# A change to a kernel

A Trainium2 kernel in Tile. Each change is traced through the code before it is run; then its result is given, and at the end why.

## The inputs

From the reference program:

~~~python
D_MODEL = 1024
BATCH = 1
SEQ = 512
DEPTH = 2
CTX_LEN = 256
GRID_W = 64
EPS = 1e-6
ROPE_BASE = 10000.0
Q_BLOCK = 128
f32 = jnp.float32
H_A = 4
DH_A = 64
DV_A = 2 * DH_A
A_W = H_A * DV_A
H_B = 4
DH_B = 128
B_W = H_B * DH_B
GDN_CHUNK = 64
CONV_K = 5
H_C = 8
DH_C = 128
WIN_R = 8
WIN_C = 16
MIX_ODD = H_C * DH_C
MIX_EVEN = A_W + B_W
EVEN_IN = 3 * A_W + 4 * B_W + 4 * H_B
EVEN_CUTS = [A_W, 2 * A_W, 3 * A_W, 3 * A_W + 3 * B_W, 3 * A_W + 4 * B_W]
FF_HIDDEN = ((8 * D_MODEL // 3 + 255) // 256) * 256
N_EVEN = (DEPTH + 1) // 2
N_ODD = DEPTH // 2
N_MIXERS = 3
PLE_DIM = 256
D_FF = 4 * D_MODEL
RMS_EPS = 1e-6
SC_WIDTH = 3
ATTN_HEAD_DIM = 128
ATTN_HEADS_PER_GROUP = D_MODEL // ATTN_HEAD_DIM
DILATED_PATTERNS = ((128, 1), (512, 4), (2048, 16))
N_ATTN_GROUPS = len(DILATED_PATTERNS)
ROPE_THETA = 500000.0
ROPE_DIM = ATTN_HEAD_DIM // 4
D_RNN = 1280
N_LRU_BLOCKS = 10
LRU_BLOCK = D_RNN // N_LRU_BLOCKS
LRU_CONV_WIDTH = 4
LRU_C = 8.0
_drawn_inputs = setup_inputs
def setup_inputs(seed=0):
    out = dict(first_inputs(seed))
    for name, value in second_inputs(seed + 1).items():
        if name != "x":
            out[name + "_2"] = value
    return out
def setup_inputs(seed=0):
    import zlib
    import numpy as np
    out = dict(_drawn_inputs(seed))
    spreads = {}
    factors = {'norm_mix': 7.424,
     'norm_ffn': 4.554,
     'diff_qk_gain': 8.0,
     'diff_lambda': 8.0,
     'diff_subln': 52.936,
     'gdn_norm': 8.0,
     'na_qk_gain': 8.0,
     'na_rpb': 64.0,
     'norm_ple_2': 200.0,
     'norm_mix_2': 7.492,
     'norm_mlp_2': 33.485,
     'p_2': 8.0,
     'attn_w_qkv_2': 3.185,
     'attn_w_o_2': 3.198,
     'ple_w_gate_2': 8.0,
     'ple_w_proj_2': 8.0}
    for name, (base, spread) in spreads.items():
        noise = np.random.default_rng([zlib.crc32(name.encode()), seed]).standard_normal(out[name].shape)
        drawn = base * np.exp(spread * noise) if base else spread * noise
        out[name] = __import__('jax').numpy.asarray(drawn.astype(out[name].dtype))
    for name, factor in factors.items():
        out[name] = (out[name] * factor).astype(out[name].dtype)
    return out
~~~

## The kernel

This version passes the check below. Parts that the changes do not touch are left out, as marked.

~~~python
from contextlib import ExitStack
import concourse.bass as bass
import concourse.tile as tile
from concourse import mybir
from concourse.masks import make_identity
F32 = mybir.dt.float32
FR = mybir.dt.float32r
I32 = mybir.dt.int32
AF = mybir.ActivationFunctionType
ALU = mybir.AluOpType
AX = mybir.AxisListType.X
P = 128
D = 1024
KT = 8
L = 512
C = 256
T = L + C
NTT = T // P
FF = 2816
EPS = 1e-6
LAM_INIT = 0.8 - 0.6
WST = 2
# ... lines 23 to 32 stand in the diff
RSQRT_BITS = 1597463007.0
TWO_PI = 6.283185307179586
PI_A = 6.28125
PI_B = 0.0019340515136718750
PI_C = 1.2556659146e-06
PI_LO = 3.1415925
def blk(w, k0, kt, c0, n):
# ... lines 40 to 43 left out
class Weights:
# ... lines 45 to 52 left out
    def load(self, i):
        b = self.b
        n = sum(kt * m for _, kt, m in self.desc[i][0])
        stage = b.wpool.tile([P, 2048], F32, tag="wst", name="wst", bufs=WST)
        off = 0
        for ap, kt, m in self.desc[i][0]:
            b.nc.sync.dma_start(stage[:, off : off + kt * m].rearrange("p (k n) -> p k n", k=kt), ap)
            off += kt * m
        self.loaded.append((stage, n))
    def split(self, i):
        b = self.b
        nc = b.nc
        stage, n = self.loaded[i]
        self.loaded[i] = None
        desc, raw = self.desc[i]
        if raw:
            ((_, kt, m),) = desc
            self.done.append(stage[:, :n].rearrange("p (k n) -> p k n", k=kt))
            return
        hi = b.wpool.tile([P, 2048], FR, tag="whi", name="whi", bufs=WSP)
        lo = b.wpool.tile([P, 2048], FR, tag="wlo", name="wlo", bufs=WSP)
        nc.scalar.copy(hi[:, :n], stage[:, :n])
        nc.vector.tensor_tensor(lo[:, :n], stage[:, :n], hi.bitcast(F32)[:, :n], ALU.subtract)
        views = []
        off = 0
        for ap, kt, m in desc:
            views.append(
                tuple(t[:, off : off + kt * m].rearrange("p (k n) -> p k n", k=kt) for t in (hi, lo))
            )
            off += kt * m
        self.done.append(views)
    def ahead(self):
        if self.hold:
            return
        while len(self.loaded) < min(len(self.desc), self.pos + WST + 1):
            self.load(len(self.loaded))
        while len(self.done) < min(len(self.desc), self.pos + WSP):
            if self.taken and not self.desc[len(self.done)][1]:
                break
            self.split(len(self.done))
    def get(self):
        self.ahead()
        v = self.done[self.pos]
        self.done[self.pos] = None
        self.pos += 1
        return v
class Builder:
    def __init__(self, ctx, tc, I, out):
        self.tc = tc
        self.nc = nc = tc.nc
        self.I = I
# ... lines 104 to 110 left out
        self.wpool = ctx.enter_context(tc.tile_pool(name="wpool", bufs=2))
        self.keep = ctx.enter_context(tc.tile_pool(name="keep", bufs=1))
# ... lines 113 to 118 left out
        self.ident = self.keep.tile([P, P], F32, name="ident")
# ... lines 120 to 130 left out
        self.steps.append((fn, [(bl, raw) for bl in blocks], lazy))
# ... lines 132 to 167 left out
    def cst(self, name, pack="consts"):
        o, n = OFF[pack][name]
        return self.packs[pack][:, o : o + n]
# ... lines 171 to 173 left out
    def t(self, n=1024):
        return self.tmp.tile([P, 1024], F32, tag="t", name="t", bufs=4)[:, :n]
    def x(self, k, c0, n):
        return self.XT[:, k, c0 : c0 + n] if c0 < L else self.XC[:, k, c0 - L : c0 - L + n]
    def evac(self, dst, src, scale=None):
# ... lines 179 to 188 left out
    def split(self, src, hi, lo):
        self.nc.scalar.copy(hi, src)
        self.nc.vector.tensor_tensor(lo, src, hi.bitcast(F32), ALU.subtract)
    def rsqrt(self, out, ms, scale=None, eps=None, root=None, tag="nw"):
# ... lines 193 to 207 left out
    def product(self, tiles, xh, xl, k0, kt, segs, outs, first=True, last=True):
# ... lines 209 to 219 left out
    def pair(self, tiles, xh, xl, k0=0, kt=KT, outs=None, first=True, last=True):
# ... lines 221 to 225 left out
    def full(self, tiles, xh, xl, k0=0, kt=KT, first=True, last=True):
# ... lines 227 to 251 left out
    def squares(self, k, c0, n, eng=None):
# ... lines 253 to 261 left out
        for c0, n in ((0, L), (L, C)):
# ... lines 263 to 280 left out
        def tile(k):
            t = self.t(n)
            for c0, m in segs:
                v = t[:, c0 : c0 + m]
                g, c = gain(k, c0 > 0), bias(k, c0 > 0)
                if grid and c0 == 0:
                    f = lambda a: a.rearrange("p (r c) -> p c r", c=64)
                    nc.vector.tensor_tensor(
                        v.rearrange("p (c r) -> p c r", r=8), f(self.x(k, c0, m)), f(rb[:, 0:L]), ALU.mult
                    )
                else:
                    nc.vector.tensor_tensor(v, self.x(k, c0, m), rb[:, c0 : c0 + m], ALU.mult)
                nc.scalar.activation(self.hh[:, k, c0 : c0 + m], v, AF.Identity, bias=c, scale=g)
                if k % 2:
                    nc.scalar.activation(v, v, AF.Identity, bias=c, scale=g)
                else:
                    nc.vector.tensor_scalar(v, v, g, c, ALU.mult, ALU.add)
            eng = nc.vector if k % 2 else nc.gpsimd
            eng.tensor_tensor(self.hl[:, k, :], t, self.hh[:, k, :].bitcast(F32), ALU.subtract)
# ... lines 300 to 303 left out
    def open_norm(self, gain):
# ... lines 305 to 307 left out
        self.next.append(self.nh.tile([P, L], F32, name="rb"))
        self.gain = gain
    def feed(self, k):
        nc = self.nc
        self.squares(k, 0, L)
        if self.gain is not None:
            g = self.vec(self.gain[0], self.gain[1] * KT + k)
            hi = self.next[0][:, k, :]
# ... lines 316 to 324 left out
        self.seen = 0
# ... lines 326 to 334 left out
    def later(self, use):
        nc = self.nc
        self.wait.append(use)
# ... lines 338 to 365 left out
        nc.scalar.activation(s, c, AF.Tanh, scale=0.5)
# ... lines 367 to 373 left out
        bufs = {"wst": WST, "whi": WSP, "wlo": WSP}
# ... lines 375 to 395 left out
    def ada_rows(self, v, part):
        nc = self.nc
        l, chunks, r, kk = part
        st, sp = r == kk == 0, r == len(chunks) - 1 and kk == 1
        if st:
            self.adaps = self.pa.tile([P, L], F32, tag="pa", name="pa") if hasattr(self, "pa") else self.ps()[:, 0:L]
        ps = self.adaps
        a = 128 * kk + 32 - 2 * r
        for k in range(4):
            nc.tensor.matmul(
                ps[32 * k : 32 * k + 32, :], self.c2[:, a + 32 * k : a + 32 * k + 32], v[:, k, :],
                start=st, stop=sp,
            )
        if not sp:
            return
        row = self.t(L)
        nc.scalar.copy(row, ps)
        for j in range(4):
            nc.tensor.matmul(
                ps[:, 32 * j : 32 * j + 32], row[:, j * P : (j + 1) * P], self.cst("sel", "fconsts"),
                start=True, stop=True,
            )
        for r, n in enumerate(chunks):
            nc.vector.tensor_tensor(
                self.M[:, l, 4 * n : 4 * n + 4, :],
                ps[:, 0:P].rearrange("p (j r) -> p j r", j=4)[:, :, 2 * r : 2 * r + 2],
                self.vec("ada_b", 48 * l + 4 * n, 4).unsqueeze(2).to_broadcast((P, 4, 2)), ALU.add,
            )
# ... lines 424 to 440 left out
    def mod_norm(self, l, grid=False, first=None):
        G = self.tmp.tile([P, KT, 2], F32, tag="G", name="G")
# ... lines 443 to 447 left out
    def norm_steps(self, l, grid=False, fill=()):
        parts = self.ada_parts(1, fill)
# ... lines 450 to 457 left out
    def open_mod(self, l, side):
        n = L if l else T
        self.enter("nm", nm=(1, None, side))
        parts = [self.nm.tile([P, KT, n + 2], FR, name=m) for m in ("nmh", "nml")]
# ... lines 462 to 464 left out
    def feed_mod(self, k, n):
        nc = self.nc
        hi, lo, _, G = self.feeds
        for z, (c0, m) in enumerate([(0, L)] + ([(L, C)] if n > L else [])):
# ... lines 469 to 475 left out
    def swiglu(self, l):
# ... lines 477 to 481 left out
        if n == T:
            segs, at = [(0, L), (L, C + 2)], [(0, L), (L, T + 2)]
            tokens = lambda a: a[:, 0:T]
            runs = [(lambda a: a[:, 0:L], T), (lambda a: a[:, L:T], T + 1)]
        else:
            segs, at = [(0, C), (C, C + 2)], [(0, C), (L, L + C + 2)]
            tokens = lambda a: a.rearrange("p (s n) -> p s n", n=a.shape[1] // 2)[:, :, 0:C]
            runs = [(tokens, L + C)]
        def product(tile):
            o = self.ps()
            hi, lo, _, _ = self.feeds
            self.product([tile], hi, lo, 0, KT, segs, [[o[:, a:e] for a, e in at]])
            return o
        parts = [(0, 8), (8, 7), (15, 7)]
        for q, (t0, nt) in enumerate(parts):
            def alloc():
                self.uh = self.hid.tile([P, 8, n], FR, tag="uh", name="uh")
                self.ul = self.hid.tile([P, 8, n], FR, tag="ul", name="ul")
            self.step(alloc)
            for i in range(nt):
                def up(v, i=i, start=q == 0 and i == 0):
# ... lines 503 to 542 left out
    def first(self, what):
# ... lines 544 to 550 left out
    def second(self, i):
        I = self.I
# ... lines 553 to 561 left out
        up, dn = I["mlp_w_up_2"][i], I["mlp_w_down_2"][i]
        for q in range(4):
            def alloc():
                self.uh = self.hid.tile([P, 8, L], FR, tag="uh", name="uh")
                self.ul = self.hid.tile([P, 8, L], FR, tag="ul", name="ul")
# ... lines 567 to 678 left out
def even_mixer(b):
# ... lines 680 to 685 left out
    def start():
        b.Y = b.dram.tile([KT, P, T], F32, name="Y")
        b.gate = b.dram.tile([P, NTT, 512], F32, name="gate")
        lv = b.cst("diff_lambda", "reps").rearrange("p (z n) -> p z n", z=4)
        pr = b.dt.tile([P, 2, 64], F32, name="lpr")
# ... lines 691 to 723 left out
    def qk(z):
        def consume(i, ps):
# ... lines 726 to 755 left out
            def turned():
                pt = b.ps()
                for m in range(8):
                    nc.tensor.transpose(pt[:, m * P : (m + 1) * P], o[:, m * P : (m + 1) * P], b.ident)
                dst = b.qkT[z][:, :, 256 * i : 256 * i + 256].rearrange("p h (t n) -> p t h n", t=2)
                src = pt.rearrange("p (t h n) -> p t h n", t=2, h=4)
# ... lines 762 to 776 left out
    scale = 64.0 ** -0.5
# ... lines 778 to 799 left out
    def mixed(u, st):
        e, z, n = st
        nc.vector.scalar_tensor_tensor(e[:, 0, :n], e[:, 1, :n], z[:, 1:2], e[:, 0, :n], ALU.mult, ALU.add)
        pt = b.ds.tile([P, 1024], F32, tag="dpt", name="pt")
# ... lines 804 to 827 left out
    def finished(h):
        pt = b.ds.tile([P, 1024], F32, tag="dpt", name="pt")
# ... lines 830 to 865 left out
        b.pa = b.ds
# ... lines 867 to 891 left out
    def gates2(g):
        pt = b.ps()
        for j in range(NTT):
            nc.tensor.transpose(pt[:, 16 * j : 16 * j + 16], g[0:16, j * P : (j + 1) * P], b.ident[0:16, 0:16])
        gt = pt[:, : 16 * NTT].rearrange("p (t c) -> p t c", c=16)
# ... lines 897 to 902 left out
        nc.scalar.activation(e, e, AF.Exp, scale=-1.0)
# ... lines 904 to 918 left out
    def gates3():
        z = b.la
        pg = b.ps()
# ... lines 922 to 935 left out
    def conv(i, ps):
        xp = b.t(776)
        for c0, n in ((0, 2), (514, 4), (774, 2)):
# ... lines 939 to 948 left out
        else:
            dst = b.t(T)
# ... lines 951 to 953 left out
        def turned():
            pt = b.ps()
            for c in range(NTT):
                nc.tensor.transpose(pt[:, c * P : (c + 1) * P], dst[:, c * P : (c + 1) * P], b.ident)
            b.evac(b.vt[:, :, (i - 8) * P : (i - 7) * P], pt[:, :T].rearrange("p (t n) -> p t n", n=P))
# ... lines 959 to 972 left out
    b.scope_step("gc", gc=(1, None))
    b.scope_step("gs1", pss=(4, SP), gr=(1, None))
    fill = b.ada_parts(0, range(4, 12)) + (b.ada_parts(1, ADA_GDN) if b.two else [])
    b.step(lambda get: delta(b, get, fill), *[b.ada_block(f) for f in fill], raw=True, lazy=True)
# ... lines 977 to 980 left out
    def load():
        b.hh = b.hp.tile([P, 7, T], FR, tag="hh", name="hh")
        b.hl = b.hp.tile([P, 7, T], FR, tag="hl", name="hl")
        for _ in b.last_scan:
            pass
        for k in range(7):
# ... lines 987 to 990 left out
            b.split(y, b.hh[:, k, :], b.hl[:, k, :])
# ... lines 992 to 995 left out
    for k in ((0, 4), (1, 5), (2, 6)):
        def first(v, k=k):
            for j in range(2):
                add(b.full(v[j : j + 1], b.hh, b.hl, 0, 7)[0], k[j])
        b.step(first, tuple(blk(wo, 0, 7, i * P, P) for i in k))
    def last(wl, v):
        tiles = cols(wl)
        for k in (3, 7):
            (o,) = b.full(v[k // 4 : k // 4 + 1], b.hh, b.hl, 0, 7, last=False)
            b.product([tiles[k]], *b.yl, 0, 1, [(0, L), (L, C)], [[o[:, 0:L], o[:, L:T]]], first=False)
# ... lines 1006 to 1010 left out
    b.leave_step("gc")
    b.leave_step("gd")
    b.step(lambda: b.open_mod(0, "left"))
    b.step(last, (blk(wo, 7, 1, 0, D),), tuple(blk(wo, 0, 7, i * P, P) for i in (3, 7)))
    b.leave_step("mo")
    b.leave_step("gs")
    b.step(lambda: delattr(b, "pa"))
    b.step(lambda: b.open_ps("b"))
def delta(b, get, fill):
# ... lines 1020 to 1035 stand in the diff
        H.update(kT=kT, qT=qT)
        st = b.gc.tile([P, 10, NTT], F32, tag="st", name="st", bufs=2)
        ssk, H["ssq"], ik, rk = (st[:, i, :] for i in range(4))
        ktm = b.gr.tile([P, NTT, P], F32, tag="ktm", name="ktm")
        for src, ss in ((kT, ssk), (qT, H["ssq"])):
            for c0, c1 in halves:
                pt = ps1()
                for c in range(c0, c1):
                    nc.tensor.transpose(pt[:, at(c, c0)], src[c], b.ident)
                sq = three(b.t(3 * P))
                nc.scalar.activation(sq, three(pt), AF.Square)
                nc.vector.tensor_reduce(ss[:, c0:c1], sq, AX, ALU.add)
                if src is kT:
                    nc.scalar.copy(ktm[:, c0:c1], three(pt))
            yield
# ... lines 1051 to 1057 stand in the diff
        for d in range(2):
            f = b.gr.tile([P, NTT, P], F32, tag="F", name="F", bufs=2)
# ... lines 1060 to 1069 stand in the diff
                        f[:, c], pg[:, at(c, c0)], AF.Relu, bias=b.G[:, d, c, h : h + 1], scale=-1.0
                    )
                last = three(pg)[:, :, (P - 1) * (1 - d)]
                nc.vector.tensor_tensor(kgs[:, c0:c1], last, b.G[:, d, c0:c1, h], ALU.subtract)
                nc.scalar.activation(gl[:, d, c0:c1], last, AF.Exp)
            nc.scalar.activation(f, f, AF.Exp, scale=-1.0)
            nc.scalar.activation(kgs, kgs, AF.Exp)
# ... lines 1077 to 1181 stand in the diff
        oa = six(b.acc)
        seen = set()
        S = [b.gc.tile([P, P], F32, tag=f"S{d}", name="S") for d in range(2)]
        for s in range(6):
            at_ = [order[d][s] for d in range(2)]
            pa, z, y, t = [None] * 2, [None] * 2, [None] * 2, [None] * 2
            for d, c in enumerate(at_):
                pa[d] = psc()
                if s:
                    nc.tensor.matmul(pa[d][:, 0:P], H["kT"][c], S[d], start=True, stop=True)
                    nc.tensor.matmul(pa[d][:, P : 2 * P], H["qT"][c], S[d], start=True, stop=True)
                    z[d] = b.gc.tile([P, P], F32, tag="zy", name="z", bufs=4)
                    nc.vector.scalar_tensor_tensor(
                        z[d], pa[d][:, 0:P], b.neG[:, d, c, h : h + 1], H["v"][:, c, :], ALU.mult, ALU.add
# ... lines 1196 to 1211 stand in the diff
                nc.tensor.matmul(pc[:, 0:P], H["A"][:, d, c], y[d], start=True, stop=True)
                if s == 0:
                    nc.scalar.copy(S[d], pc[:, P : 2 * P])
                    nc.scalar.activation(oa[:, c], pc[:, 0:P], AF.Copy, scale=-1.0)
                else:
                    if s < 5:
                        nc.vector.scalar_tensor_tensor(
                            S[d], S[d], H["gl"][:, d, c : c + 1], pc[:, P : 2 * P], ALU.mult, ALU.add
                        )
                    nc.vector.tensor_tensor(oa[:, c], t[d], pc[:, 0:P], ALU.subtract)
            seen.update(at_)
            yield
        gt = six(b.t(T))
        nc.sync.dma_start(gt, b.gate[:, :, h * P : (h + 1) * P])
        o = b.acc
        sq = b.t(T)
        nc.scalar.activation(sq, o, AF.Square)
        r = b.tmp.tile([P, 8], F32, tag="rs", name="rs")[:, :NTT]
        nc.vector.tensor_reduce(r, six(sq), AX, ALU.add)
        w_ = b.tmp.tile([P, 8], F32, tag="rs2", name="rs2")[:, :NTT]
# ... lines 1232 to 1238 stand in the diff
        for c0, c1 in halves:
            pt = psc()
            for c in range(c0, c1):
                nc.tensor.transpose(pt[:, at(c, c0)], o[:, c * P : (c + 1) * P], b.ident)
            b.evac(y2[:, c0 * P : c1 * P], pt[:, : 3 * P], b.vec("gdn_norm"))
        if h < 3:
            nc.sync.dma_start(b.Y[4 + h], y2)
        else:
            b.yl = [b.tmp.tile([P, 1024], FR, tag="t", name="yl", bufs=4)[:, :T].unsqueeze(1) for _ in range(2)]
            b.split(y2, b.yl[0][:, 0], b.yl[1][:, 0])
            if b.dbg is not None:
                nc.sync.dma_start(b.dbg[0, 7], y2)
        for r in (h, 4 + h):
            nc.sync.dma_start(b.XT[:, r, :], b.rest[:, r, 0:L])
# ... lines 1253 to 1272 stand in the diff
    w = b.I["odd_w_in"][0]
    wo = b.I["odd_w_out"][0]
    nc = b.nc
    scale = float(P) ** -0.5
    win = [0, 64, 192, 256]
    b.leave_step("ps_b")
    b.scope_step("nps", pa=(1, SP), att=(1, SP))
    b.scope_step("om", hp=(1, None, "right"))
    b.norm_steps(1, True, ADA_NA if b.two else ())
    def start():
# ... lines 1283 to 1287 left out
        nc.vector.tensor_scalar(b.gq, b.vec("na_qk_gain", 0), scale, None, ALU.mult)
    b.step(start)
    flip, unflip = b.cst("flip", "fconsts"), b.cst("unflip", "fconsts")
    kT, qT, V, Vs, B = {}, {}, {}, {}, {}
    def bias(p):
# ... lines 1293 to 1295 left out
        for x in range(8):
            src = bass.AP(tensor=r.tensor, offset=r.offset + (8 * x + 2 * p) * 8 * 63, ap=[[1, 16], [63, 16], [1, 48]])
            nc.scalar.dma_start(al[16 * x : 16 * x + 16], src)
        m = b.cst("namask", "fconsts").rearrange("p (v c) -> p v c", v=3)
        for v in range(3):
            nc.gpsimd.tensor_tensor(
                B[p][:, v].rearrange("p h r c -> p (h r) c"), al[:, :, 16 - 8 * v : 48 - 8 * v],
                m[:, v, :].unsqueeze(1).to_broadcast((P, 16, 32)), ALU.add,
            )
    def columns(view, groups, consume):
        ((wh, wl),) = view
        for t0, nt in groups:
            ps = b.ps()
            for js in ((0, 2), (1, 3)) if nt == 4 else ((0,), (1,)):
                for k in range(KT):
                    for j in js:
                        o = ps[:, 256 * j : 256 * j + 256]
                        at = slice((t0 + j) * P, (t0 + j + 1) * P)
                        nc.tensor.matmul(o, b.hh[:, k, at], wh[:, k, :], start=k == 0, stop=False)
                        nc.tensor.matmul(o, b.hh[:, k, at], wl[:, k, :], start=False, stop=False)
                        nc.tensor.matmul(o, b.hl[:, k, at], wh[:, k, :], start=False, stop=k == KT - 1)
                b.drain()
            consume(t0, nt, ps)
    def normed(ps, nt, dst, perm, gain):
        n = 256 * nt
        x = b.t(n)
        nc.scalar.copy(x, ps[:, :n])
# ... lines 1323 to 1325 left out
        nc.vector.tensor_reduce(r, sq.rearrange("p (g n) -> p g n", n=P), AX, ALU.add)
        b.rsqrt(r, r, 1.0 / P, EPS)
        x3 = x.rearrange("p (g n) -> p g n", n=P)
        nc.vector.tensor_tensor(x3, x3, r.unsqueeze(2).to_broadcast((P, 2 * nt, P)), ALU.mult)
        def turned():
            pt = b.ps()
            for m in range(2 * nt):
                nc.tensor.transpose(pt[:, m * P : (m + 1) * P], x[:, m * P : (m + 1) * P], perm)
            src = pt[:, :n].rearrange("p (t h n) -> p h t n", t=nt, h=2)
            d = lambda h: dst(h).rearrange("p (t n) -> p t n", n=P)
            nc.scalar.activation(d(0), src[:, 0], AF.Copy, scale=gain)
            nc.vector.tensor_scalar(d(1), src[:, 1], gain, None, ALU.mult)
        b.defer(turned)
    ALL = ((0, 4), (4, 2))
    def project(p):
        def kfn(v):
            b.queue += [lambda: None] * (NOP0 if p == 0 else NOP1)
            bias(p)
            kT[p] = b.na.tile([P, 2, T], F32, tag="kT", name="kT", bufs=2)
# ... lines 1345 to 1359 left out
        def qfn(v):
            qT[p] = b.na.tile([P, 2, L], F32, tag="qT", name="qT", bufs=2)
# ... lines 1362 to 1382 left out
    def mixed(e):
        pt = b.att.tile([P, 512], F32, tag="apt", name="pt")
# ... lines 1385 to 1389 left out
    def values(p, h, t, pT):
        if t == 0:
            b.po = b.pa.tile([P, L], F32, tag="pa", name="po")
# ... lines 1393 to 1403 left out
        src = b.po.rearrange("p (c r) -> p c r", r=8)
# ... lines 1405 to 1411 left out
        if p == 3:
            hi = rows(b.hh[:, k, :])
# ... lines 1414 to 1440 left out
    for i in range(0, KT, 2):
        def first(v, i=i):
# ... lines 1443 to 1447 left out
        tiles = cols(v)
# ... lines 1449 to 1494 left out
def dilated(b):
    nc = b.nc
    NB = (7, 4, 4)
    scale = float(P) ** -0.5
# ... lines 1499 to 1519 left out
        c0 = 4 * min(g, 1) + 2 * i
        return [b.rt[:, c0 + j : c0 + j + 1] for j in range(2)]
    def rotated(i, ps, g, ft):
# ... lines 1523 to 1538 left out
        def turned():
            pt = b.ps()
            for m in range(8):
                nc.tensor.transpose(pt[:, m * P : (m + 1) * P], x[:, m * P : (m + 1) * P], b.ident)
            src = pt.rearrange("p (t h n) -> p t h n", t=2, h=4)
# ... lines 1544 to 1591 left out
    def factors(hf):
# ... lines 1593 to 1597 left out
        for g in range(2):
# ... lines 1599 to 1605 left out
            wt = b.dil.tile([P, 4, 3, 4], F32, tag="fw", name="fw", bufs=2)
# ... lines 1607 to 1617 left out
    def values(hf):
# ... lines 1619 to 1625 left out
        E, V, fac = b.E, b.V, b.fac
# ... lines 1627 to 1634 left out
        def turned(h, g):
            n = NB[g]
            pt = b.ps()
# ... lines 1638 to 1670 left out
    for hf in range(2):
        def clear():
            b.E, b.st, b.fm, b.V = [], [], [], []
        b.step(clear)
        for g in range(3):
            for a in range(2):
                def qk(*views, g=g, a=a):
# ... lines 1678 to 1681 left out
                    b.fm.append(ft)
# ... lines 1683 to 1687 left out
        for g in range(3):
            def vfn(*views, g=g, hf=hf):
# ... lines 1690 to 1695 left out
                b.V.append(v)
# ... lines 1697 to 1716 left out
PACKS = {
    "vecs": [
        ("norm_mix", 16), ("norm_ffn", 16), ("norm_mix_2", 16), ("norm_mlp_2", 16), ("norm_ple_2", 16),
        ("norm_final_2", 8), ("sc_w_conv_2", 24), ("ada_b", 96), ("cc", 16), ("diff_subln", 1), ("gdn_norm", 1),
        ("na_qk_gain", 2), ("gdn_conv", 60),
    ],
    "reps": [("diff_qk_gain", 128), ("diff_lambda", 256)],
    "greps": [("gdn_a_log", 8), ("gdn_dt_bias", 8)],
    "consts": [
# ... lines 1726 to 1733 stand in the diff
    _o = 0
    OFF[_pack] = {}
    for _n, _w in _items:
        OFF[_pack][_n] = (_o, _w)
        _o += _w
def constants():
    import numpy as np
    NEG = np.float32(-1e30)
    c = {}
    c["invf"] = np.broadcast_to((500000.0 ** (-2.0 * np.arange(16) / 32)).astype(np.float32), (P, 16))
    q, k = np.arange(P)[:, None], np.arange(P)[None, :]
    c["cmask"] = np.where(k <= q, 0, NEG)
    c["g0mask"] = np.concatenate([np.where(k >= q, 0, NEG), c["cmask"]], 1)
    c["g2mask"] = np.where((k <= q) & (k % 4 == q % 4), 0, NEG)
    c["sel"] = (q % 32 == np.arange(32)[None]) * 1.0
    t = np.arange(L)
    inv = np.float32(10000.0) ** (-np.arange(16, dtype=np.float32) / np.float32(16))
    ang = np.concatenate([(t // 64)[:, None] * inv, (t % 64)[:, None] * inv], -1).astype(np.float32)
    tok = lambda a: a.reshape(4, P, 32).transpose(1, 0, 2).reshape(P, P)
    c["ropec"], c["ropes"] = tok(np.cos(ang)), tok(np.sin(ang))
    r, a = np.arange(P) // 16, np.arange(P) % 16
    f = np.zeros((P, P))
    f[(15 - a) * 8 + 7 - r, np.arange(P)] = 1
    c["flip"], c["unflip"] = f, f.T
    m = np.empty((P, 3, 32), np.float32)
    for v, (t0, k0) in enumerate(((0, 0), (16, 8), (48, 32))):
        qc = t0 + 15 - a[:, None]
        kc = k0 + np.arange(32)[None, :]
        s = np.clip(qc - 8, 0, 48)
        m[:, v] = np.where((kc >= s) & (kc < s + 16), 0, NEG)
    c["namask"] = m.reshape(P, 96)
    s, e = q, k
    c["bm"] = (s // 16 == e // 16) * 1.0
    c["dm"] = (q % 16 == np.arange(16)[None]) * 1.0
# ... lines 1768 to 1778 stand in the diff
    }
WEIGHTS = (
    "ada_w", "ffn_w_in", "ffn_w_out", "even_w_in", "even_w_out", "odd_w_in", "odd_w_out", "sc_w_in_2", "sc_w_out_2",
    "attn_w_qkv_2", "attn_w_o_2", "mlp_w_up_2", "mlp_w_down_2", "ple_w_gate_2", "ple_w_proj_2",
)
def layout(inputs):
    import numpy as np
    a = {n: np.ascontiguousarray(inputs[n]) for n in WEIGHTS}
    a["xT"] = np.ascontiguousarray(inputs["x"][0].T)
    a["ctxT"] = np.ascontiguousarray(inputs["ctx"][0].T)
    a["pT"] = np.ascontiguousarray(inputs["p_2"][:, 0].transpose(0, 2, 1))
    src = dict(inputs)
    src["cc"] = np.concatenate([np.asarray(inputs["c"]).reshape(-1), np.asarray(inputs["c_ctx"]).reshape(-1)])
    a["vecs"] = np.ascontiguousarray(
        np.concatenate([np.asarray(src[n]).reshape(-1, P).T for n, _ in PACKS["vecs"]], axis=1)
    )
    for pack in ("reps", "greps"):
        rep = np.concatenate([np.asarray(inputs[n]).reshape(-1) for n, _ in PACKS[pack]])
        a[pack] = np.ascontiguousarray(np.broadcast_to(rep, (P, rep.size)))
    a.update(constants())
    t = np.arange(L)
    order = np.stack([t, t.reshape(P, 4).T.reshape(-1)])
    a["pos"] = np.ascontiguousarray(inputs["positions_2"][0][order].reshape(8, P).T)
    rpb = np.pad(inputs["na_rpb"][0], ((0, 0), (0, 0), (16, 16)))
    a["rpbr"] = np.ascontiguousarray(np.stack([rpb[:, x : x + 8] for x in range(8)]))
    return a
def build(tc, I, out, parts=("1.0", "1.1", "2.0", "2.1"), dbg=None):
    with ExitStack() as ctx:
# ... lines 1807 to 1809 left out
        first = [p for p in parts if p[0] == "1"]
        second = [p for p in parts if p[0] == "2"]
        b.two = len(first) == 2
        if first:
            b.enter("first", fp=(1, None))
# ... lines 1815 to 1819 left out
            if first[0] == "1.0":
# ... lines 1821 to 1825 left out
            if first[0] == "1.0":
# ... lines 1827 to 1829 left out
            for p in first:
                b.first(p)
            if first[-1] == "1.0":
                b.step(b.xc.close)
            b.leave_step("first")
# ... lines 1835 to 1852 left out
def kernel(**inputs):
# ... lines 1854 to 1860 left out
    I = {
# ... lines 1862 to 1869 left out
~~~

## The check

Each version is built for the chip and then run in the instruction-level simulator with its race detector on. The run must end, and the outputs must be finite and agree with the reference within bounds. A version can fail by a data race, a semaphore race, a deadlock, NaN or inf, wrong values, a read of memory that it has not written, or a refusal by the build. The simulator fills memory that was never written with NaN and refuses most reads of bytes that still belong to an earlier tile. Tile gives a tile its slot at its first write; tiles of one tag take their slots in the order in which the code first writes them, while other ready work may be reordered; a deadlock over slots is found when the kernel is built. The race detector takes semaphore waits and drains, with what follows from them, as order. Queue order serves between TensorE's matmuls and transposes, except in the row-tile case below; on another engine it does not order a compute instruction's write after an earlier compute instruction's read, whatever the distance. It also counts as data races, when nothing orders them, two engines on one PSUM bank and 32-partition quadrant, reads included; two matmuls from different row tiles of one tiling mode into one bank and quadrant; and two Pool instructions in which different Q7 cores both read or both write the same 16 partitions, the cores being counted from each operand's start partition. A wait on an engine's compute instruction covers its earlier compute instructions. Most reads of SBUF or PSUM bytes last written under another tensor's name are refused, padding included.

## Change 1, to the kernel above

~~~diff
--- before.py
+++ after.py
@@ -23,10 +23,9 @@
 WSP = 2
 ADA_GDN = (0, 1, 2, 3, 6, 7, 8, 9, 10, 11)
 ADA_NA = (4, 5)
-GSLOT = 13
-GLAG = 2
-GADA = 8
-GM = 4
+GSLOT = 14
+GSOLVE = 19
+GADA = 6
 NOP0 = 7
 NOP1 = 6
 LATER = (0, 1, 1, 1, 0, 0)
@@ -1020,16 +1019,27 @@
     nc = b.nc
     order = [[4, 5, 0, 1, 2, 3], [5, 4, 3, 2, 1, 0]]
     six = lambda a: a.rearrange("p (t n) -> p t n", n=P)
-    bcn = lambda a: a.unsqueeze(2).to_broadcast((P, NTT, P))
     halves = ((0, 3), (3, 6))
     ps1 = lambda: b.pss.tile([P, 512], F32, tag="ps1", name="ps1")
     psc = lambda: b.psc.tile([P, 512], F32, tag="psc", name="psc")
     tri = [b.cst(f"tri{d}", "gconsts") for d in range(2)]
     bm, dm = (b.cst(n, "gconsts") for n in ("bm", "dm"))
-    dmc = dm.unsqueeze(1).to_broadcast((P, NTT, 16))
     at = lambda c, c0: slice((c - c0) * P, (c - c0 + 1) * P)
     three = lambda ps: six(ps[:, : 3 * P])
+    triple = lambda a: a.unsqueeze(1).to_broadcast((P, 3, P))
     heads = {}
+    idr = b.gk.tile([P, P], FR, name="idr")
+    nc.vector.tensor_copy(idr, b.ident)
+    off = [b.gk.tile([P, P], FR, name=f"off{d}") for d in range(2)]
+    for d in range(2):
+        nc.vector.tensor_scalar(off[d], tri[d], -1.0, 1e30, ALU.add, ALU.mult)
+    sel = b.wpool.tile([P, 2048], FR, tag="wlo", name="rowsel", bufs=WSP).rearrange("p (j n) -> p j n", j=16)
+    nc.vector.tensor_tensor(
+        sel, bm.unsqueeze(1).to_broadcast((P, 16, P)), dm.unsqueeze(2).to_broadcast((P, 16, P)), ALU.mult
+    )
+    u32 = b.wpool.tile([P, 2048], F32, tag="wlo", name="u32", bufs=WSP)[:, : 2 * T]
+    nc.vector.memset(u32, 0.0)
+    u32 = u32.rearrange("p (d c n) -> p d c n", d=2, n=P)
     def common(h):
         H = heads[h] = {}
         kT, qT = ([b.x(r, c * P, P) for c in range(NTT)] for r in (4 + h, h))
@@ -1051,7 +1061,8 @@
         b.rsqrt(ik, ssk, 1.0, EPS, rk)
         nc.vector.tensor_tensor(ik, ik, ik, ALU.mult)
         v = H["v"] = b.vt[:, :, h * P : (h + 1) * P]
-        nc.gpsimd.tensor_tensor(v, v, bcn(rk), ALU.mult)
+        for c in range(NTT):
+            nc.scalar.activation(v[:, c], v[:, c], AF.Copy, scale=rk[:, c : c + 1])
         gl = H["gl"] = b.gc.tile([P, 2, NTT], F32, tag="gl", name="gl", bufs=2)
         kg = H["kg"] = b.gc.tile([P, 2, NTT, P], F32, tag="kg", name="kg", bufs=2)
         F = []
@@ -1060,10 +1071,11 @@
             kap, kgs = st[:, 4 + 2 * d, :], st[:, 5 + 2 * d, :]
             for c0, c1 in halves:
                 pg = ps1()
+                nc.tensor.matmul(three(pg), idr, triple(off[d]), start=True, stop=False)
                 for c in range(c0, c1):
                     nc.tensor.matmul(
                         pg[:, at(c, c0)], b.la[:, c, 4 * d + h : 4 * d + h + 1].to_broadcast((P, P)), tri[d],
-                        start=True, stop=True,
+                        start=False, stop=c == c1 - 1,
                     )
                 for c in range(c0, c1):
                     nc.scalar.activation(
@@ -1077,105 +1089,143 @@
             nc.vector.tensor_tensor(kap, b.beta[:, :, 4 * d + h], ik, ALU.mult)
             nc.vector.tensor_tensor(kgs, kgs, kap, ALU.mult)
             nc.vector.tensor_scalar(kap, kap, -1.0, None, ALU.mult)
-            nc.vector.tensor_tensor(f, f, bcn(kap), ALU.mult)
-            nc.gpsimd.tensor_tensor(kg[:, d], ktm, bcn(kgs), ALU.mult)
+            for c in range(NTT):
+                nc.scalar.activation(f[:, c], f[:, c], AF.Copy, scale=kap[:, c : c + 1])
+            for c in range(NTT):
+                nc.scalar.activation(kg[:, d, c], ktm[:, c], AF.Copy, scale=kgs[:, c : c + 1])
             F.append(f)
             yield
-        U = H["U"] = [b.gr.tile([P, NTT, P], F32, tag=f"U{d}", name="U") for d in range(2)]
+        U = H["U"] = b.gr.tile([P, 2, NTT, P], F32, tag="U", name="U")
         A = H["A"] = b.gc.tile([P, 2, NTT, P], F32, tag="A", name="A", bufs=2)
-        for src, dst in ((kT, U), (qT, [A[:, 0], A[:, 1]])):
+        for src, dst in ((kT, U), (qT, A)):
             for c0, c1 in halves:
                 pk = ps1()
                 for c in range(c0, c1):
                     nc.tensor.matmul(pk[:, at(c, c0)], kT[c], src[c], start=True, stop=True)
                 for d in range(2):
-                    nc.vector.tensor_tensor(dst[d][:, c0:c1], three(pk), F[d][:, c0:c1], ALU.mult)
+                    nc.vector.tensor_tensor(dst[:, d, c0:c1], three(pk), F[d][:, c0:c1], ALU.mult)
                 yield
+        H["P"] = b.gc.tile([P, 2, NTT, P], F32, tag="Pm", name="Pm", bufs=2)
+        yield
+    def dirs(t, o0, o1, *dims):
+        return bass.AP(tensor=t.tensor, offset=t.offset + o0, ap=[t.ap[0], [o1 - o0, 2], *dims])
+    def solve(h):
+        U, Pm = heads[h]["U"], heads[h]["P"]
+        ud = b.gr.tile([P, 2, NTT, 32], F32, tag="ud", name="ud")
+        for a in range(0, P, 32):
+            nc.scalar.copy(ud[a : a + 32], U[a : a + 32, :, :, a : a + 32])
+        um = b.cst("um", "gconsts").rearrange("p (d n) -> p d n", d=2)
         for d in range(2):
-            nc.gpsimd.tensor_tensor(A[:, d], A[:, d], tri[d].unsqueeze(1).to_broadcast((P, NTT, P)), ALU.mult)
-        H["P"] = [b.gc.tile([P, NTT, P], F32, tag=f"Pm{d}", name="Pm", bufs=2) for d in range(2)]
+            nc.vector.tensor_tensor(
+                ud[:, d], ud[:, d], um[:, d].unsqueeze(1).to_broadcast((P, NTT, 32)), ALU.mult
+            )
+        uc = b.gr.tile([P, 2 * NTT, 16], F32, tag="uc", name="uc")
+        nc.vector.tensor_reduce(uc, ud.rearrange("p d c (k e) -> p (d c) e k", e=16), AX, ALU.add)
+        dmc = dm.unsqueeze(1).to_broadcast((P, 2 * NTT, 16))
+        nc.vector.tensor_tensor(uc, uc, dmc, ALU.add)
+        us = b.gr.tile([P, 2, 2 * NTT * 16], FR, tag="us", name="us")
+        uf = uc.rearrange("p c e -> p (c e)")
+        b.split(uf, us[:, 0], us[:, 1])
+        u16 = b.wpool.tile([P, 2048], F32, tag="whi", name="u16", bufs=WSP)[:, : 2 * T]
+        u16 = u16.rearrange("p (d c n) -> p d c n", d=2, n=P)
+        for d in range(2):
+            m = b.cst(f"lv{d}", "gconsts").unsqueeze(1).to_broadcast((P, NTT, P))
+            nc.vector.tensor_tensor(u16[:, d], U[:, d], m, ALU.mult)
+            for a in (0, 64):
+                j, e = (a, a + 32) if d == 0 else (a + 32, a)
+                nc.scalar.copy(u32[j : j + 32, d, :, e : e + 32], U[j : j + 32, d, :, e : e + 32])
         yield
-    def solve(h, d):
-        U, Pm = heads[h]["U"][d], heads[h]["P"][d]
-        um = six(b.t(T))
-        nc.vector.tensor_tensor(um, U, b.cst(f"um{d}", "gconsts").unsqueeze(1).to_broadcast((P, NTT, P)), ALU.mult)
-        uc = b.gr.tile([P, NTT, 16], F32, tag="uc", name="uc", bufs=2)
-        nc.vector.tensor_reduce(uc, um.rearrange("p c (k e) -> p c e k", e=16), AX, ALU.add)
-        nc.vector.tensor_tensor(uc, uc, dmc, ALU.add)
-        vj = b.gr.tile([P, 16, 96], F32, tag="vj", name="vj")
-        nc.vector.tensor_tensor(
-            vj, uc.rearrange("p c e -> p (c e)").unsqueeze(1).to_broadcast((P, 16, 96)),
-            dm.unsqueeze(2).to_broadcast((P, 16, 96)), ALU.mult,
-        )
-        vj = vj.rearrange("p j n -> p (j n)")
-        wt = [b.wpool.tile([P, 2048], F32, tag=t, name=t, bufs=WSP) for t in ("whi", "wlo")]
-        ul = [six(wt[i][:, o : o + T]) for i, o in ((0, 0), (1, 0), (1, T))]
-        for l in range(3):
-            m = b.cst(f"lv{1 - d}{l}", "gconsts").unsqueeze(1).to_broadcast((P, NTT, P))
-            nc.gpsimd.tensor_tensor(ul[l], U, m, ALU.mult)
+        n2 = 2 * NTT * 16
+        ub = b.gr.tile([P, 16 * n2], F32, tag="ub", name="ub")
+        for j in range(0, 16, 2):
+            pu = ps1()
+            for i in range(2):
+                o = pu[:, n2 * i : n2 * i + n2]
+                nc.tensor.matmul(o, sel[:, j + i], us[:, 0], start=True, stop=False)
+                nc.tensor.matmul(o, sel[:, j + i], us[:, 1], start=False, stop=True)
+            nc.scalar.copy(ub[:, n2 * j : n2 * j + 2 * n2], pu[:, : 2 * n2])
+            if j % 4 == 2:
+                yield
+        pc = b.gr.tile([P, n2], F32, tag="pc", name="pc")
+        nc.vector.tensor_copy(pc.rearrange("p (c e) -> p c e", e=16), dmc)
+        pr = b.gr.tile([P, n2], F32, tag="pr", name="pr", bufs=2)
+        for i in range(1, 16):
+            n, r = i + 1, 15 - i
+            p4 = pr[:, : 2 * NTT * n].rearrange("p (d c j) -> p d c j", d=2, j=n)
+            nc.vector.tensor_tensor(
+                p4, dirs(pc, 0, NTT * 16 + r, [16, NTT], [1, n]),
+                dirs(ub, i, r * n2 + NTT * 16 + r, [16, NTT], [n2, n]), ALU.mult,
+            )
+            nc.vector.tensor_reduce(dirs(pc, i, NTT * 16 + r, [16, NTT]), p4, AX, ALU.add)
+            if i in (4, 8, 12):
+                yield
+        pc4 = pc.rearrange("p (d c e) -> p d c e", d=2, e=16)
+        for d in range(2):
+            nc.vector.tensor_tensor(
+                Pm[:, d].rearrange("p c (k e) -> p c k e", e=16), pc4[:, d].unsqueeze(2).to_broadcast((P, NTT, 8, 16)),
+                bm.rearrange("p (k e) -> p k e", e=16).unsqueeze(1).to_broadcast((P, NTT, 8, 16)), ALU.mult,
+            )
         yield
-        ub = b.gr.tile([P, 16, NTT, 16], F32, tag=f"ub{d}", name="ub")
-        uf = ub.rearrange("p j c e -> p (j c e)")
-        for z in range(0, 1536, 512):
-            pu = ps1()
-            nc.tensor.matmul(pu, bm, vj[:, z : z + 512], start=True, stop=True)
-            nc.scalar.copy(uf[:, z : z + 512], pu)
-        yield
-        pc = b.gr.tile([P, NTT, 16], F32, tag="pc", name="pc", bufs=2)
-        nc.vector.tensor_copy(pc, dmc)
-        pr = b.gr.tile([P, 96], F32, tag="pr", name="pr", bufs=2)
-        for e in range(1, 16) if d == 0 else range(14, -1, -1):
-            js = slice(0, e + 1) if d == 0 else slice(e, 16)
-            n = js.stop - js.start
-            p3 = pr[:, : NTT * n].rearrange("p (c j) -> p c j", j=n)
-            nc.vector.tensor_tensor(p3, pc[:, :, js], ub[:, js, :, e].rearrange("p j c -> p c j"), ALU.mult)
-            nc.vector.tensor_reduce(pc[:, :, e], p3, AX, ALU.add)
-            if e in (5, 10):
-                yield
-        nc.vector.tensor_tensor(
-            Pm.rearrange("p c (k e) -> p c k e", e=16), pc.unsqueeze(2).to_broadcast((P, NTT, 8, 16)),
-            bm.rearrange("p (k e) -> p k e", e=16).unsqueeze(1).to_broadcast((P, NTT, 8, 16)), ALU.mult,
-        )
-        yield
-        Qm = b.gr.tile([P, NTT, P], F32, tag=f"Qm{d}", name="Qm")
-        for c0, c1 in halves:
+        Qm = b.gr.tile([P, 2, NTT, P], F32, tag="Qm", name="Qm")
+        parts = [(d, c0, c1) for d in range(2) for c0, c1 in halves]
+        for d, c0, c1 in parts:
             pt = ps1()
             for c in range(c0, c1):
-                nc.tensor.transpose(pt[:, at(c, c0)], Pm[:, c], b.ident)
-            nc.scalar.copy(Qm[:, c0:c1], three(pt))
+                nc.tensor.transpose(pt[:, at(c, c0)], Pm[:, d, c], b.ident)
+            nc.scalar.copy(Qm[:, d, c0:c1], three(pt))
         yield
-        for l in range(2):
-            vv = b.gr.tile([P, NTT, P], F32, tag="vv", name="vv", bufs=2)
-            for c0, c1 in halves:
+        H = P // 2
+        lo, hi = slice(0, H), slice(H, P)
+        ends = ((lo, hi), (hi, lo))
+        quarter = lambda a: a[:, : NTT * H].rearrange("p (c n) -> p c n", n=H)
+        for l, ul in enumerate((u16, u32)):
+            vv = b.gr.tile([P, 2, NTT, P], F32, tag="vv", name="vv")
+            for d, c0, c1 in parts:
                 pv = ps1()
+                nc.tensor.matmul(three(pv), idr, triple(idr), start=True, stop=False)
                 for c in range(c0, c1):
-                    nc.tensor.matmul(pv[:, at(c, c0)], ul[l][:, c], Qm[:, c], start=True, stop=True)
-                nc.scalar.copy(vv[:, c0:c1], three(pv))
+                    nc.tensor.matmul(
+                        pv[:, at(c, c0)], ul[:, d, c], Qm[:, d, c], start=False, stop=c == c1 - 1
+                    )
+                nc.scalar.copy(vv[:, d, c0:c1], three(pv))
+                if (d, c0) == (0, 3):
+                    yield
             yield
-            for c0, c1 in halves:
-                pe = ps1()
-                for c in range(c0, c1):
-                    nc.tensor.matmul(pe[:, at(c, c0)], Pm[:, c], vv[:, c], start=True, stop=True)
+            for d, c0, c1 in parts:
+                if l == 0:
+                    pe = ps1()
+                    for c in range(c0, c1):
+                        nc.tensor.matmul(pe[:, at(c, c0)], Pm[:, d, c], vv[:, d, c], start=True, stop=True)
+                elif c0 == 0:
+                    J = ends[d][0]
+                    pe = quarter(ps1())
+                    for c in range(NTT):
+                        nc.tensor.matmul(pe[J, c], Pm[J, d, c, J], vv[J, d, c, J], start=True, stop=True)
                 pd = ps1()
                 for c in range(c0, c1):
-                    nc.tensor.matmul(pd[:, at(c, c0)], vv[:, c], Pm[:, c], start=True, stop=True)
-                nc.vector.tensor_tensor(Qm[:, c0:c1], three(pe), Qm[:, c0:c1], ALU.add)
-                nc.vector.tensor_tensor(Pm[:, c0:c1], three(pd), Pm[:, c0:c1], ALU.add)
+                    nc.tensor.matmul(pd[:, at(c, c0)], vv[:, d, c], Pm[:, d, c], start=True, stop=True)
+                if l == 0:
+                    nc.scalar.copy(Qm[:, d, c0:c1], three(pe))
+                elif c0 == 0:
+                    nc.scalar.copy(Qm[J, d, :, J], pe[J])
+                nc.vector.tensor_copy(Pm[:, d, c0:c1], three(pd))
+                if (d, c0) == (0, 3):
+                    yield
             yield
-        H = P // 2
-        lo, hi = slice(0, H), slice(H, P)
-        J, E = (lo, hi) if d == 0 else (hi, lo)
-        quarter = lambda a: a[:, : NTT * H].rearrange("p (c n) -> p c n", n=H)
-        vv = b.gr.tile([P, NTT, P], F32, tag="vv", name="vv", bufs=2)
-        pv = quarter(ps1())
-        for c in range(NTT):
-            nc.tensor.matmul(pv[E, c], ul[2][:, c, E], Qm[:, c, J], start=True, stop=True)
-        nc.scalar.copy(vv[E, :, 0:H], pv[E])
+        vv = b.gr.tile([P, 2, NTT, P], F32, tag="vv", name="vv")
+        for d in range(2):
+            J, E = ends[d]
+            pv = quarter(ps1())
+            for c in range(NTT):
+                nc.tensor.matmul(pv[E, c], U[J, d, c, E], Qm[J, d, c, J], start=True, stop=True)
+            nc.scalar.copy(vv[E, d, :, 0:H], pv[E])
         yield
-        pd = quarter(ps1())
-        for c in range(NTT):
-            nc.tensor.matmul(pd[J, c], vv[E, c, 0:H], Pm[E, c, E], start=True, stop=True)
-        nc.vector.tensor_tensor(Pm[J, :, E], pd[J], Pm[J, :, E], ALU.add)
+        for d in range(2):
+            J, E = ends[d]
+            pd = quarter(ps1())
+            for c in range(NTT):
+                nc.tensor.matmul(pd[J, c], vv[E, d, c, 0:H], Pm[E, d, c, E], start=True, stop=True)
+            nc.scalar.copy(Pm[J, d, :, E], pd[J])
         yield
     def scan(h):
         H = heads[h]
@@ -1196,16 +1246,16 @@
                     )
                     t[d] = b.gc.tile([P, P], F32, tag="qs", name="qs", bufs=2)
                     nc.scalar.activation(t[d], pa[d][:, P : 2 * P], AF.Copy, scale=b.eG[:, d, c, h : h + 1])
-                    if c in seen:
-                        nc.gpsimd.tensor_tensor(t[d], t[d], oa[:, c], ALU.add)
                 else:
                     z[d] = H["v"][:, c, :]
             for d, c in enumerate(at_):
                 pu = pa[d][:, 2 * P : 3 * P]
-                nc.tensor.matmul(pu, H["P"][d][:, c], z[d], start=True, stop=True)
+                nc.tensor.matmul(pu, H["P"][:, d, c], z[d], start=True, stop=True)
                 y[d] = b.gc.tile([P, P], F32, tag="zy", name="y", bufs=4)
                 nc.scalar.copy(y[d], pu)
             for d, c in enumerate(at_):
+                if c in seen:
+                    nc.vector.tensor_tensor(t[d], t[d], oa[:, c], ALU.add)
                 pc = psc()
                 if s < 5:
                     nc.tensor.matmul(pc[:, P : 2 * P], H["kg"][:, d, c], y[d], start=True, stop=True)
@@ -1232,7 +1282,8 @@
         nc.vector.tensor_scalar(w_, H["ssq"], EPS, 4.0 * P * EPS, ALU.add, ALU.mult)
         nc.vector.scalar_tensor_tensor(r, r, 4.0 / P, w_, ALU.mult, ALU.add)
         b.rsqrt(r, r, tag="nws")
-        nc.gpsimd.tensor_tensor(gt, gt, bcn(r), ALU.mult)
+        for c in range(NTT):
+            nc.scalar.activation(gt[:, c], gt[:, c], AF.Copy, scale=r[:, c : c + 1])
         yield
         nc.vector.tensor_tensor(six(o), six(o), gt, ALU.mult)
         y2 = b.t(T)
@@ -1253,20 +1304,23 @@
             nc.sync.dma_start(b.XC[:, r, :], b.rest[:, r, L:T])
     work = []
     for h in range(4):
-        work += [(GSLOT * h, common(h)), (GSLOT * h + 9, solve(h, 0)), (GSLOT * h + 9 + GLAG, solve(h, 1))]
+        work += [(GSLOT * h, common(h)), (GSLOT * h + 9, solve(h))]
         if h < 3:
-            work.append((GSLOT * h + 9 + GLAG + 13, scan(h)))
+            work.append((GSLOT * h + 9 + GSOLVE, scan(h)))
     b.last_scan = scan(3)
     b.W.taken = True
     fill = list(fill)
-    slot = 0
+    slots = 3 * GSLOT + 9 + GSOLVE
+    first = slots - GADA
+    slot, given = 0, 0
     while work:
         work = [(s, g) for s, g in work if s > slot or next(g, g) is not g]
         slot += 1
-        if fill and slot > GADA and slot % GM:
-            b.ada_rows(get(), fill.pop(0))
-    while fill:
-        b.ada_rows(get(), fill.pop(0))
+        while given < len(fill) and slot > GADA and given * first < len(fill) * (slot - GADA):
+            b.ada_rows(get(), fill[given])
+            given += 1
+    for part in fill[given:]:
+        b.ada_rows(get(), part)
     b.W.taken = False
 def odd_mixer(b):
     SP = bass.MemoryType.PSUM
@@ -1726,8 +1780,7 @@
         ("invf", 16), ("cmask", P), ("g0mask", 2 * P), ("g2mask", P),
     ],
     "fconsts": [("sel", 32), ("ropec", P), ("ropes", P), ("flip", P), ("unflip", P), ("namask", 96)],
-    "gconsts": [("tri0", P), ("tri1", P), ("bm", P), ("um0", P), ("um1", P), ("dm", 16)]
-    + [(f"lv{d}{l}", P) for d in range(2) for l in range(3)],
+    "gconsts": [("tri0", P), ("tri1", P), ("bm", P), ("um", 64), ("dm", 16), ("lv0", P), ("lv1", P)],
 }
 OFF = {}
 for _pack, _items in PACKS.items():
@@ -1768,11 +1821,11 @@
     for d in range(2):
         ok = (s <= e) if d == 0 else (s >= e)
         c[f"tri{d}"] = ok * 1.0
-        c[f"um{d}"] = c["bm"] * ok * (s != e)
-        for l in range(3):
-            n = 16 << l
-            up = ((s // n) % 2 == 0) & (e // n == s // n + 1)
-            c[f"lv{d}{l}"] = (up.T if d == 0 else up) * 1.0
+        up = ((s // 16) % 2 == 0) & (e // 16 == s // 16 + 1)
+        c[f"lv{d}"] = (up.T if d else up) * 1.0
+    x = np.arange(32)[None, :]
+    same = q % 32 // 16 == x // 16
+    c["um"] = np.concatenate([same * (q % 16 < x % 16), same * (q % 16 > x % 16)], 1) * 1.0
     return {
         pack: np.ascontiguousarray(np.concatenate([c[n].astype(np.float32) for n, _ in PACKS[pack]], axis=1))
         for pack in ("consts", "fconsts", "gconsts")
~~~

### Trace

1. The hunks in order.
 - Constants: GSLOT 13 to 14, GSOLVE 19, GADA 6; GLAG and GM are gone.
 - Delta preamble: `idr` and `off` in `gk`; `sel` and `u32` in the two `wlo` slots of `wpool`, once for all heads.
 - `common`: `v`, `f`, `kg` scaled per chunk on ScalarE; mask matmul into `pg`; `U` becomes one `gr` tile [P,2,6,128]; A loses its triangle multiply; `P` becomes one `gc` tile.
 - `solve`: both directions in one generator; new `ud`, `uc`, `us`, `u16`, `ub`, `pc`, `pr`, `Qm`, `vv`; `ps1` banks.
 - `scan`: the add of `oa` moves later, to VectorE; `H["P"]` indexing.
 - Tail: the gate multiply goes per chunk to ScalarE.
 - Scheduler: one solve per head, new pacing of `fill`.
 - Packs: `um` 64 wide, `lv0`, `lv1`.

2. Mask matmul. `off` is (tri-1)*1e30, so 0 or -1e30. `nc.tensor.matmul(three(pg), idr, triple(off[d]), start=True, stop=False)` covers 384 columns of one bank and puts `off[p,n]` there. The later matmuls have `start=False` and add, since the first set the bits on those columns (the Trainium skill, PSUM page). Relu of G minus pg is 1e30 where masked, and exp(-1e30) is 0. Column `(P-1)*(1-d)`, used for `last`, is 127 for d=0 and 0 for d=1, where tri is all ones, so it stays finite. F is triangular, and A needs no further mask. Closed.

3. Masks of the levels. Old d=0 used `lv1{l}`, which was `up`; new `lv0` is `up`. The `u32` copies take rows a, columns a+32 for d=0 and the mirror for d=1: the same blocks as old level 1. `um` drops the diagonal. Quadrant starts 0, 32, 64, 96 are used. Closed.

4. Algebra. `vv` = I + u^T Q, and `pd` = vv^T P = P + P^T-side product, which equals the old add, so copying is right. At l=1 only the J block of Q is renewed, and only `Qm[J, d, c, J]` is read afterwards. `pe` reads `Pm[J]` before the Pm copy in code order. Last level: U[J, E] is the old `ul[2]` block. That read is new: `nc.tensor.matmul(pv[E, c], U[J, d, c, E], Qm[J, d, c, J], ...)` sits near the end of solve, where the old code read U only at its beginning. This goes to step 6.

5. Slots of the scheduler. Each trip of `while work` advances every generator whose start is at most `slot` by one segment.
 - `common`: 2 yields (kT, qT), 2 (F), 4 (U and A halves), 1 after P: 9. U's halves are segments 5 and 6, at slots 14h+4 and 14h+5.
 - `solve`: yield 1 after the `u32` copies; 4 in the `ub` loop (j = 2, 6, 10, 14); 3 at i = 4, 8, 12; 1 after Pm; 1 after Qm; 4 for each of two levels; 2 at the end: 20. Segment k runs at slot 14h+8+k. Segments 15 and 16 are the l=1 `vv` of d=0 and d=1, 19 is the U read, 20 the last write of Pm at slot 14h+28. `GSOLVE = 19` starts scan(h) at 14h+28, after it in the list, which confirms the count.
 - solve(h+1) starts at 14h+23, so the two solves overlap in six slots.

6. Question: is U(h) finished before U(h+1) is written? For h=0: `U = H["U"] = b.gr.tile([P, 2, NTT, P], F32, tag="U", name="U")` has no `bufs`, and the scope is `gr=(1, None)`, so there is one slot; tiles in that pool that want two say `bufs=2`. U(1) is first written at slot 18 by `nc.vector.tensor_tensor(dst[:, d, c0:c1], three(pk), F[d][:, c0:c1], ALU.mult)`. The last read of U(0) is segment 19 of solve(0), slot 27. So the write of U(1) must wait for a release that comes nine slots later in code. By itself this need not lock, since other ready work may be moved ahead. What segment 19 needs decides it.

7. Question: does segment 19 of solve(0) need anything that needs U(1)? Two chains are tested.
 - `u32` is one tile for all heads. solve(1) segment 1, slot 23, writes `nc.scalar.copy(u32[j : j + 32, d, :, e : e + 32], U[j : j + 32, d, :, e : e + 32])` from U(1). solve(0) segment 16, slot 24, reads `ul[:, d, c]` with ul = `u32`, d=1. In code order this read follows that write, so it depends on it. Then `Pm` and `vv` of d=1 in segments 17 and 18 follow, and segment 19 reads `Qm[J, 1, c, J]` renewed from them. Chain: U(1) write, waits for release of U(0), waits for segment 19 with d=1, waits for segment 16, waits for the `u32` write, waits for U(1). A cycle.
 - `ps1`: solve(1) segment 2, slot 24, takes `pu` whose matmul reads `us`, made from U(1). solve(0) segments 17 to 19, slots 25 to 27, take `ps1` tiles later. Tiles of one tag are first written in code order, so segment 19's `pv` waits for that `pu`, which waits for U(1). The same cycle by a second path.
 Neither chain depends on timing, as both follow from code order and one slot. The finding is a slot deadlock, met when the build allocates.

8. The same `u32` order is also a value fault: head 0's d=1 level 32 would use head 1's blocks. It would show only if U had a second slot.

9. `wlo` slots. The next weights while delta runs are the raw `fill` blocks, and `taken` stops further splits. `sel` and `u32` then hold both `wlo` slots until the last solve, and no split is written between. `memset` fills all of `u32`'s 1536 columns before any read. Closed.

10. `dirs`. pc has 192 columns; the write for d=1 is at 96+15-i plus 16c, at most 190 at i=1. `ub` reads reach at most column 16*192-1. In bounds. Closed.

11. Row tiles: each `pv`, `pd` or `pe` of the 64-row form has its own `ps1` tile and a single J, so one row tile for each bank; reuse waits for the ScalarE copy. Closed.

12. `scan`: `t[d]` is added to on VectorE before the subtract, and `oa[:, c]` of a seen chunk was written in an earlier step. Scaling with `rk[:, c : c + 1]` gives ScalarE a [P,1] operand, which it takes. Closed.

13. Weighing. The cycle through U's single slot and `u32`, doubled by the order of `ps1`, is certain and comes first, at build. The mixed-up `u32` values rank behind, as the kernel would not get to run. The forecast is a deadlock found by the build.

Verdict before the run: it deadlocks (chance of passing: 4 in 100).

### Result

The version deadlocked.

~~~text
DeadlockException: Deadlock detected!
Tile pc_4724 (needed by I-4725, InstTensorCopy from kernel.py::1150) is waiting for a slot of tag 'pc' (without tag= or offset=, a tile's tag is its name) of pool 'gr' (bufs=1); all of that tag's slots are held by pc_4004.
Tile U_3693 (needed by I-3699, InstTensorTensor from kernel.py::1106) is waiting for a slot of tag 'U' (without tag= or offset=, a tile's tag is its name) of pool 'gr' (bufs=1); all of that tag's slots are held by U_3370.
Tile pa_4448 (needed by I-4449, InstMatmult from kernel.py::404) is waiting for a slot of tag 'pa' (without tag= or offset=, a tile's tag is its name) of pool 'pa' (bufs=1); all of that tag's slots are held by pa_3390.
Tile wst_4446 (needed by I-4447, InstDMACopy from kernel.py::58) is waiting for a slot of tag 'wst' (without tag= or offset=, a tile's tag is its name) of pool 'wpool' (bufs=2); all of that tag's slots are held by wst_4191, wst_4334.
If the tiles on a line above must be live at the same time, raise bufs= for their tag or give some of them another tag.
  line 1919, in kernel: with _tile.TileContext(nc) as tc:
~~~

## Trying a fix

Steps 6 and 7 found it. U_3693 waits on U_3370: the lone `U` slot stays held until segment 19, which needs a later `u32` write made from U(1). The pc, pa and wst lines likely report work stalled behind it. Saving U's far blocks early and writing `u32` later frees both orders without a second U.

~~~diff
--- before.py
+++ after.py
@@ -1127,12 +1127,12 @@
         uf = uc.rearrange("p c e -> p (c e)")
         b.split(uf, us[:, 0], us[:, 1])
-        u16 = b.wpool.tile([P, 2048], F32, tag="whi", name="u16", bufs=WSP)[:, : 2 * T]
-        u16 = u16.rearrange("p (d c n) -> p d c n", d=2, n=P)
+        wide = b.wpool.tile([P, 2048], F32, tag="whi", name="u16", bufs=WSP)
+        u16 = wide[:, : 2 * T].rearrange("p (d c n) -> p d c n", d=2, n=P)
+        u64 = wide[:, 2 * T : 2 * T + NTT * 64].rearrange("p (c n) -> p c n", n=64)
         for d in range(2):
             m = b.cst(f"lv{d}", "gconsts").unsqueeze(1).to_broadcast((P, NTT, P))
             nc.vector.tensor_tensor(u16[:, d], U[:, d], m, ALU.mult)
-            for a in (0, 64):
-                j, e = (a, a + 32) if d == 0 else (a + 32, a)
-                nc.scalar.copy(u32[j : j + 32, d, :, e : e + 32], U[j : j + 32, d, :, e : e + 32])
+            j = 64 * d
+            nc.scalar.copy(u64[j : j + 64], U[j : j + 64, d, :, 64 - j : P - j])
         yield
         n2 = 2 * NTT * 16
@@ -1147,4 +1147,8 @@
             if j % 4 == 2:
                 yield
+        for d in range(2):
+            for a in (0, 64):
+                j, e = (a, a + 32) if d == 0 else (a + 32, a)
+                nc.scalar.copy(u32[j : j + 32, d, :, e : e + 32], U[j : j + 32, d, :, e : e + 32])
         pc = b.gr.tile([P, n2], F32, tag="pc", name="pc")
         nc.vector.tensor_copy(pc.rearrange("p (c e) -> p c e", e=16), dmc)
@@ -1218,5 +1222,5 @@
             pv = quarter(ps1())
             for c in range(NTT):
-                nc.tensor.matmul(pv[E, c], U[J, d, c, E], Qm[J, d, c, J], start=True, stop=True)
+                nc.tensor.matmul(pv[E, c], u64[J, c], Qm[J, d, c, J], start=True, stop=True)
             nc.scalar.copy(vv[E, d, :, 0:H], pv[E])
         yield
~~~

U(h) is last read in segment 6, slot 14h+14, before U(h+1) at 14h+18; `u32` is rewritten at 14h+28, after its reads at 14h+24. The 384 columns of `u64` fit the 512 spare ones of `u16`, and two `whi` slots cover the overlap. `kg` and `gl` are taken at 14h+30 while scan(h) reads them to 14h+32, but that scan needs nothing from the new head. A fault hidden behind the deadlock is the main risk. Chance of passing: 77 in 100.

The patched version passed the check.

The pass confirms that the slot cycle is gone and that the outputs agree with the reference within bounds; it does not show which of step 7's two chains the build met. The patch cures the fault: `U` is read for the last time before the next head writes it. It gives up the early release of the `whi` slot, now held until segment 19. None of the three hunks was tested alone, and the patched version was not run on a chip.

## Why change 1 failed

The rule of Tile: tiles of one tag share its slots, and a slot is handed on once every access of the old tile is done. A first write may wait for reads that come later in code, unless one of those reads itself waits for that write, for example through data or through the order in which another tag's tiles are first written.

The kernel before the change also had single slots for `U`. It read `U` only in the first segment of each solve, in trips 9 and 11 for head 0, ahead of head 1's first write in trip 17.

On a chip. The build stops while the instructions are being ordered, so no program exists and nothing reaches a chip.

The trace in hindsight. Steps 6 and 7 decided it, and the recount of step 5 holds: nine segments in `common`, twenty in `solve`. One sentence of step 7 misplaces work: segment 17 is d=0 only. The `vv` of d=1 comes from segment 16, and its `Qm` and `Pm` are renewed in segment 18; the chain holds all the same. Step 8's value fault follows from code order, and the patched version avoids it, since head 1's `u32` copies fall in trip 28, after the read in trip 24. Step 8 is too narrow in tying it to a second slot for `U`: a version with `u64` alone, which would end the cycle and leave the `u32` copies in segment 1, would have it too. No such version is shown, so the wrong values themselves were not seen in a run.

To carry over. When a change moves a tile's last access later in code, compare its place with the first write of the tile that must take over its slot: the next one of the tag for a single slot. If the access comes later, follow whether it depends on the new tile, for example through data, shared buffers or tag order.
